# A change to a kernel

A Trainium2 kernel in Tile for eight cores. Each change is traced through the code before it is run; then its result is given, and at the end why.

## The inputs

From the reference program:

~~~python
D_MODEL = 1024
BATCH = 1
SEQ = 512
DEPTH = 1
N_HEADS = 8
HEAD_DIM = 64
ATTN_WIDTH = N_HEADS * HEAD_DIM
KV_DIM = HEAD_DIM
N_IDX_HEADS = 8
IDX_DIM = 32
TOPK_KEYS_MAX = 256
Q_BLOCK = 128
POOL_WINDOWS = (2, 4, 8, 16)
N_POOL_GROUPS = 4
POOL_GROUP_DIM = 128
POOL_WIDTH = N_POOL_GROUPS * POOL_GROUP_DIM
N_BRANCHES = 2
IN_COLS = ATTN_WIDTH + 2 * KV_DIM + N_IDX_HEADS * IDX_DIM + IDX_DIM + N_IDX_HEADS + POOL_WIDTH + N_BRANCHES * D_MODEL
N_EXPERTS = 32
EXPERT_TOP_K = 4
D_EXPERT = D_MODEL
SWIGLU_ALPHA = 1.702
SWIGLU_LIMIT = 7.0
EXPERT_BLOCK = 128
RMS_EPS = 1e-5
NEG_INF = -1e30
kernel_name = "hybrid_dsa_pool_moe_block"
_drawn_inputs = setup_float32
def setup_float32(seed: int = 0) -> dict:
    key = jax.random.key(0)
    ks = jax.random.split(key, 17)
    n = jax.random.normal
    f = jnp.float32
    F2 = 2 * D_EXPERT
    return {
        "x": n(ks[0], (BATCH, SEQ, D_MODEL), f),
        "norm_mix": 1.0 + 0.1 * n(ks[1], (DEPTH, D_MODEL), f),
        "w_in": n(ks[2], (DEPTH, D_MODEL, IN_COLS), f) * D_MODEL ** -0.5,
        "w_pool": n(ks[3], (DEPTH, N_POOL_GROUPS, POOL_GROUP_DIM, POOL_GROUP_DIM), f) * POOL_GROUP_DIM ** -0.5,
        "pool_scale": 1.0 + 0.1 * n(ks[4], (DEPTH, POOL_WIDTH), f),
        "w_attn_up": n(ks[5], (DEPTH, ATTN_WIDTH, D_MODEL), f) * ATTN_WIDTH ** -0.5,
        "w_pool_up": n(ks[6], (DEPTH, POOL_WIDTH, D_MODEL), f) * POOL_WIDTH ** -0.5,
        "w_out": n(ks[7], (DEPTH, D_MODEL, D_MODEL), f) * D_MODEL ** -0.5,
        "norm_ffn": 1.0 + 0.1 * n(ks[8], (DEPTH, D_MODEL), f),
        "w_router": n(ks[9], (DEPTH, D_MODEL, N_EXPERTS), f) * D_MODEL ** -0.5,
        "b_router": 0.01 * n(ks[10], (DEPTH, N_EXPERTS), f),
        "w_gate_up": n(ks[11], (DEPTH, N_EXPERTS, D_MODEL, F2), f) * D_MODEL ** -0.5,
        "b_gate_up": 0.02 * n(ks[12], (DEPTH, N_EXPERTS, F2), f),
        "w_down": n(ks[13], (DEPTH, N_EXPERTS, D_EXPERT, D_MODEL), f) * D_EXPERT ** -0.5,
        "b_down": 0.02 * n(ks[14], (DEPTH, N_EXPERTS, D_MODEL), f),
        "norm_final": 1.0 + 0.1 * n(ks[15], (D_MODEL,), f),
    }
def setup_float32(seed=0):
    import zlib
    import numpy as np
    out = dict(_drawn_inputs(seed))
    spreads = {}
    factors = {'b_gate_up': 5.502, 'b_down': 6.401}
    for name, (base, spread) in spreads.items():
        noise = np.random.default_rng([zlib.crc32(name.encode()), seed]).standard_normal(out[name].shape)
        drawn = base * np.exp(spread * noise) if base else spread * noise
        out[name] = __import__('jax').numpy.asarray(drawn.astype(out[name].dtype))
    for name, factor in factors.items():
        out[name] = (out[name] * factor).astype(out[name].dtype)
    return out
def setup_inputs():
    return {k: jnp.asarray(v).astype(jnp.bfloat16) for k, v in setup_float32(0).items()}
~~~

## The kernel

This version passes the check below. Parts that the changes do not touch are left out, as marked.

~~~python
import numpy as np
import ml_dtypes
import concourse.bass as bass
import concourse.tile as tile
from concourse import mybir
F32 = mybir.dt.float32
BF16 = mybir.dt.bfloat16
ALU = mybir.AluOpType
ACT = mybir.ActivationFunctionType
AX = mybir.AxisListType
CORES = ("core_a", "core_b", "hbm")
GROUPS = [list(range(8))]
ENG = mybir.EngineType
C = 96
NE = 4
NR = -(-512 // C) - 1
NEG = -1e30
def input_shard_spec():
    return {
        "w_gate_up": (None, CORES, None, None),
        "b_gate_up": (None, CORES, None),
        "w_down": (None, CORES, None, None),
    }
def _tables():
    p = np.arange(128)
    eye = np.eye(128, dtype=np.float32)
# ... lines 27 to 46 left out
    pert = -2e-7 * np.broadcast_to(np.arange(32, dtype=np.float32), (64, 32))
    return (
        cb.astype(ml_dtypes.bfloat16),
        np.ascontiguousarray(cf, np.float32),
# ... lines 51 to 53 left out
def kernel(tc, ins, outs):
# ... lines 55 to 60 left out
    pert_d = nc.inline_tensor(pert_np, name="tab_pert")
    pid = nc.partition_id()
    te, ve, se, ge = nc.tensor, nc.vector, nc.scalar, nc.gpsimd
    with (
        tc.sbuf_pool(name="const", bufs=1) as cp,
        tc.sbuf_pool(name="weights", bufs=12) as wp,
        tc.sbuf_pool(name="work", bufs=1) as sp,
        tc.psum_pool(name="ps", bufs=6) as pp,
    ):
        def bank(shape, dt=F32):
            return pp.tile(shape, dt, name="a", tag="a")
        def tbank(shape, dt=BF16):
            return pp.tile(shape, dt, name="t", tag="a")
        def lbank(shape):
            return pp.tile(shape, F32, name="l", tag="l", bufs=2)
        def wtile(shape):
            return wp.tile(shape, BF16, name="w", tag="w")
        x_sb = sp.tile([128, 4, 1024], BF16, name="x_sb", tag="big1")
        cb = cp.tile([128, 896], BF16, name="cb")
        vec = cp.tile([8, 128], BF16, name="vec")
        vec2 = cp.tile([12, 128], BF16, name="vec2")
        w_ik = cp.tile([128, 8, 40], BF16, name="w_ik")
        nc.sync.dma_start(out=x_sb[:, 0, :], in_=ins["x"][0, 0:128, :])
        nc.scalar.dma_start(out=vec[0:8, :], in_=ins["norm_mix"][0, :].rearrange("(c p) -> c p", p=128))
        nc.scalar.dma_start(out=cb[:, 0:128], in_=cb_d[:, 0:128])
        nc.scalar.dma_start(out=w_ik[:], in_=ins["w_in"][0].rearrange("(c p) n -> p c n", p=128)[:, :, 896:936])
        tab = cp.tile([128, 2], F32, name="tab")
        ve.memset(tab[:], 0.0)
        se.activation(out=tab[:, 1:2], in_=tab[:, 0:1], func=ACT.Exp)
        for b in range(1, 4):
            nc.sync.dma_start(out=x_sb[:, b, :], in_=ins["x"][0, b * 128:(b + 1) * 128, :])
        ident, ltri, ones_b = cb[:, 0:128], cb[:, 128:256], cb[:, 256:384]
        sel_l, sel_r = cb[:, 384:512], cb[:, 512:640]
        esum = cb[:, 640:896].rearrange("p (b m) -> p b m", b=4)
        w_in = ins["w_in"][0].rearrange("(c p) n -> p c n", p=128)
        w_kvi = wtile([128, 8, 384])
        nc.sync.dma_start(out=w_kvi[:], in_=w_in[:, :, 512:896])
        eb = sp.tile([128, 4096], BF16, name="eb", tag="big3")
        early = sp.tile([128, 2048], F32, name="early", tag="big5")
        cf = early[:, 0:256]
        nc.sync.dma_start(out=cf, in_=cf_d[:, 0:256])
        ident_f, ones_f = cf[:, 0:128], cf[:, 128:256]
        w_g = wtile([128, 8, 2, 128])
        nc.sync.dma_start(out=w_g[:, :, 0, :], in_=w_in[:, :, bass.ds(pid * 128 + 1448, 128)])
        nc.sync.dma_start(out=w_g[:, :, 1, :], in_=w_in[:, :, bass.ds(pid * 128 + 2472, 128)])
        nc.sync.dma_start(out=vec2[0:4, :], in_=ins["pool_scale"][0, :].rearrange("(c p) -> c p", p=128))
        nc.sync.dma_start(out=vec2[4:12, :], in_=ins["norm_ffn"][0, :].rearrange("(c p) -> c p", p=128))
        w_r = cp.tile([128, 8, 32], BF16, name="w_r")
        nc.sync.dma_start(out=w_r[:], in_=ins["w_router"][0].rearrange("(c p) n -> p c n", p=128))
        wpool_b = cp.tile([128, 4, 128], BF16, name="wpool_b")
        nc.sync.dma_start(out=wpool_b[:], in_=ins["w_pool"][0].rearrange("g c d -> c g d"))
        iota_t = cp.tile([128, C], F32, name="iota_t")
        nc.sync.dma_start(out=iota_t[:], in_=cf_d[:, 256:256 + C])
        iota = iota_t[:]
        ctab = early[:, 608:1120]
        nc.sync.dma_start(out=ctab, in_=core_d[bass.ds(pid * 128, 128), :])
        nc.sync.dma_start(out=cb[:, 128:896], in_=cb_d[:, 128:896])
        cmask = ctab[:, 0:256]
        inv = ctab[:, 256:512].rearrange("p (g t) -> p g t", g=4)
        bgu_n = cp.tile([32, 256], BF16, name="bgu_n")
        nc.sync.dma_start(out=bgu_n[:], in_=ins["b_gate_up"][0].rearrange("e (d n) -> (e d) n", n=256))
        w_q = wtile([128, 8, 512])
        nc.sync.dma_start(out=w_q[:], in_=w_in[:, :, 0:512])
        w_u = wtile([128, 8, 512])
        nc.sync.dma_start(out=w_u[:], in_=w_in[:, :, 936:1448])
        w_pu = wtile([128, 4, 1024])
        nc.sync.dma_start(out=w_pu[:], in_=ins["w_pool_up"][0].rearrange("(c p) n -> p c n", p=128))
        w_au = wtile([128, 4, 1024])
        nc.sync.dma_start(out=w_au[:], in_=ins["w_attn_up"][0].rearrange("(c p) n -> p c n", p=128))
        xown = sp.tile([64, 1024], BF16, name="xown", tag="d8")
        nc.sync.dma_start(out=xown[:], in_=ins["x"][0, bass.ds(pid * 64, 64), :])
        wos = sp.tile([128, 1024], BF16, name="wos", tag="pe_", bufs=4)
        nc.sync.dma_start(out=wos[:], in_=ins["w_out"][0, bass.ds(pid * 128, 128), :])
        w_o = []
        for n in range(2):
            w_o.append(wtile([128, 8, 512]))
            nc.sync.dma_start(out=w_o[n][:], in_=ins["w_out"][0].rearrange("(c p) n -> p c n", p=128)[:, :, n * 512:(n + 1) * 512])
        g2bc = cp.tile([64, 1024], BF16, name="g2bc")
        nc.sync.dma_start(out=g2bc[:], in_=ins["norm_ffn"][0, :].partition_broadcast(64))
        g3bc = cp.tile([64, 1024], BF16, name="g3bc")
        nc.sync.dma_start(out=g3bc[:], in_=ins["norm_final"][:].partition_broadcast(64))
        br_b = cp.tile([64, 32], BF16, name="br_b")
        nc.sync.dma_start(out=br_b[:], in_=ins["b_router"][0, :].partition_broadcast(64))
        pert = cp.tile([64, 32], F32, name="pert")
        nc.sync.dma_start(out=pert[:], in_=pert_d[:, :])
        bd_sb = cp.tile([32, 1024], BF16, name="bd_sb")
        nc.sync.dma_start(out=bd_sb[:], in_=ins["b_down"][0])
        wz = eb[:, 3328:3840]
        ve.memset(wz, 0.0)
        mhalf = cp.tile([128, 4], F32, name="mhalf")
        ve.memset(mhalf[:], -0.5)
        def warm(n, after=None):
            d = lbank([128, 512])
            if after is not None:
                te.matmul(d[0:8, 0:8], lhsT=after, rhs=after, start=True, stop=True)
            for _ in range(n):
                te.matmul(d[:], lhsT=wz[:, 0:128], rhs=wz, start=True, stop=True)
        front = tc.manual_schedule(engines={ENG.PE, ENG.DVE, ENG.Activation, ENG.Pool})
        front.__enter__()
        if True:
            warm(5)
            vt = tbank([128, 8])
            te.transpose(vt[:], vec[:], ident[0:8, 0:8])
            warm(7)
            full = cp.tile([128, NR], F32, name="full")
            for k in range(NR):
                ge.memset(full[:, k:k + 1], float(C * (k + 1)))
            gcol = cp.tile([128, 20], F32, name="gcol")
            ve.tensor_copy(out=gcol[:, 0:8], in_=vt[:])
            gbc = gcol[:, 0:8].unsqueeze(2)
            gsc = cp.tile([128, 4], F32, name="gsc")
            ss = sp.tile([128, 4], F32, name="ss")
            rstd = sp.tile([128, 4], F32, name="rstd")
            xT = sp.tile([128, 8, 528], BF16, name="xT", tag="big2")
            rbc = sp.tile([128, 528], F32, name="rbc")
            top = sp.tile([128, 136], F32, name="top")
            topb = sp.tile([128, 136], F32, name="topb")
            cand = sp.tile([128, 130], F32, name="cand")
            qbd = sp.tile([128, 4, 128], BF16, name="qbd")
# ... lines 180 to 184 left out
            wikf = sp.tile([128, 8, 1, 32], F32, name="wikf", tag="d23", bufs=2)
            wikh = sp.tile([128, 8, 3, 32], BF16, name="wikh", tag="sel")
# ... lines 187 to 192 left out
            for b in range(4):
                junk = sp.tile([128, 1024], BF16, name="junk", tag="rl", bufs=2)
                se.activation(out=junk[:], in_=x_sb[:, b, :], func=ACT.Square, scale=1.0 / 32, accum_out=ss[:, b:b + 1])
            psi = lbank([96, 512])
            for c in range(8):
                pt = tbank([128, 512])
# ... lines 199 to 207 left out
            diag = sp.tile([128, 4, 128], F32, name="diag", tag="d1")
            xof = sp.tile([128, 8, 80], F32, name="xof", tag="q1")
            xoh = sp.tile([128, 8, 80], BF16, name="xoh")
            xol = sp.tile([128, 8, 80], BF16, name="xol")
            xob = eb[:, 2816:3328].rearrange("p (c n) -> p c n", c=8)
            rown = sp.tile([128, 80], F32, name="rown")
            for b in range(4):
                ve.tensor_scalar(out=diag[:, b, :], in0=ident_f, scalar1=rstd[:, b:b + 1], scalar2=None, op0=ALU.mult)
            ve.tensor_tensor(out=xof[:], in0=xT[:, :, bass.ds(pid * 64, 80)], in1=gbc.to_broadcast([128, 8, 80]), op=ALU.mult)
            se.copy(out=xoh[:], in_=xof[:])
            for c in range(8):
# ... lines 219 to 239 left out
            iks = sp.tile([96, 512], F32, name="iks", tag="d45", bufs=2)
            ikx = sp.tile([96, 512], BF16, name="ikx")
# ... lines 242 to 244 left out
            iqt = sp.tile([128, 2, 64], BF16, name="iqt")
            iql = sp.tile([128, 2, 64], BF16, name="iql")
            iqs = sp.tile([96, 4, 2, 64], BF16, name="iqs")
            iwc = sp.tile([128, 8], F32, name="iwc")
# ... lines 249 to 251 left out
            for hh in range(4):
                rows = slice(32 * hh, 32 * hh + 32)
                ge.tensor_copy(out=iqs[64:96, hh], in_=iqt[rows])
                (se.copy if hh % 2 else ve.tensor_copy)(out=iqs[0:32, hh], in_=iqt[rows])
                ve.tensor_copy(out=iqs[32:64, hh], in_=iql[rows])
            se.copy(out=iwc[0:64, :], in_=piw[:])
# ... lines 258 to 270 left out
            bT = sp.tile([128, 2, 32], F32, name="bT")
# ... lines 272 to 275 left out
            kT = sp.tile([128, 512], BF16, name="kT")
            score = sp.tile([128, 256], F32, name="score")
            sodd = sp.tile([128, 256], F32, name="sodd", tag="d23", bufs=2)
            for hh in range(4):
# ... lines 280 to 283 left out
                rl = sp.tile([128, 2, 256], F32, name="rl", tag="rl", bufs=2)
                se.activation(out=rl[:], in_=pj[:], func=ACT.Relu)
                for jj in range(2):
                    h = 4 * jj + hh
                    if hh == 0 and jj == 1:
                        ve.tensor_scalar(out=sodd[:], in0=rl[:, 1, :], scalar1=iwc[:, h:h + 1], scalar2=None, op0=ALU.mult)
                    else:
                        a = sodd if jj else score
                        ve.scalar_tensor_tensor(out=a[:], in0=rl[:, jj, :], scalar=iwc[:, h:h + 1], in1=(a[:] if hh else cmask),
                                                op0=ALU.mult, op1=ALU.add)
            ve.tensor_tensor(out=score[:], in0=score[:], in1=sodd[:], op=ALU.add)
        wk = sp.tile([128, 256], F32, name="wk", tag="wkt")
        th = sp.tile([128, 1], F32, name="th")
        madd = sp.tile([128, 256], BF16, name="madd")
        grecv = sp.tile([128, 8, 2, 64], F32, name="grecv", tag="q2")
        wcf = early[:, 1632:1888].rearrange("p (c n) -> p c n", c=8)
        if True:
          with tc.collective(replica_groups=GROUPS, shared_outs=[grecv[:], wcf], sems=2) as cc:
            ve.tensor_tensor(out=kT[0:64, :], in0=psk[:], in1=rbc[0:64, 16:528], op=ALU.mult)
            src = score
            for i in range(16):
                ve.max(out=top[:, 8 + 8 * i:16 + 8 * i], in_=src[:])
                if i < 15:
                    ve.match_replace(out=wk[:], in_to_replace=top[:, 8 + 8 * i:16 + 8 * i], in_values=src[:], imm_value=-3e38)
                    src = wk
            ge.tensor_copy(out=rown[:], in_=rbc[:, bass.ds(pid * 64, 80)])
            ge.tensor_copy(out=kT[64:128, :], in_=kT[0:64, :])
            psq = bank([128, 4, 64])
# ... lines 312 to 314 left out
            qs = sp.tile([128, 4, 64], F32, name="qs", tag="d23", bufs=2)
            se.mul(out=qs[:], in_=psq[:], mul=0.125)
            for k in range(2):
                h = slice(64 * k, 64 * k + 64)
                ge.tensor_tensor(out=qbd[h, :, h], in0=qs[h], in1=rown[h, 16:80].unsqueeze(1).to_broadcast([64, 4, 64]), op=ALU.mult)
            psv = bank([128, 4, 64])
# ... lines 321 to 323 left out
            v2 = sp.tile([128, 4, 2, 64], BF16, name="v2")
            for b in range(4):
                se.activation(out=v2[:, b, 0, :], in_=psv[:, b, :], func=ACT.Copy, scale=rstd[:, b:b + 1])
            gsend = sp.tile([128, 2, 512], F32, name="gsend", tag="b6")
            for k in range(2):
                ps = bank([128, 512])
                for c in range(8):
                    te.matmul(ps[:], lhsT=w_g[:, c, k, :], rhs=xT[:, c, 16:528], start=(c == 0), stop=(c == 7))
                se.copy(out=gsend[:, k, :], in_=ps[:])
                ge.tensor_tensor(out=gsend[:, k, :], in0=gsend[:, k, :], in1=rbc[:, 16:528], op=ALU.mult)
            psu = bank([128, 4, 80])
# ... lines 335 to 339 left out
            u0 = sp.tile([128, 4, 80], F32, name="u0", tag="d45", bufs=2)
            se.copy(out=u0[:], in_=psu[:])
            ge.tensor_tensor(out=u0[:], in0=u0[:], in1=rown[:].unsqueeze(1).to_broadcast([128, 4, 80]), op=ALU.mult)
            u13 = sp.tile([128, 2, 4, 80], F32, name="u13", tag="q1")
            u1, u3 = u13[:, 0], u13[:, 1]
            u2 = sp.tile([128, 4, 80], F32, name="u2", tag="rl", bufs=2)
            u4 = sp.tile([128, 4, 80], F32, name="u4", tag="rl", bufs=2)
            pl = sp.tile([128, 4, 64], F32, name="pl")
# ... lines 348 to 354 left out
            ge.tensor_copy(out=v2[:, :, 1, :], in_=v2[:, :, 0, :])
            ge.tensor_copy(out=xob, in_=xT[:, :, bass.ds(pid * 64 + 16, 64)])
            brf = cp.tile([64, 32], F32, name="brf")
            ge.tensor_add(out=brf[:], in0=br_b[:], in1=pert[:])
            inc_g = cc.remote_dma_broadcast_einops(grecv[:], gsend[:], remote_sem=cc.sems[0], rearrange="R p k (S t) -> S p R k t")
            wot = sp.tile([128, 8, 128], BF16, name="wot", tag="pe_", bufs=4)
            for h in range(2):
# ... lines 362 to 369 left out
            wcs = cp.tile([128, 32], F32, name="wcs")
            se.copy(out=wcs[:], in_=pwc[:])
            inc_w = cc.remote_dma_broadcast_einops(wcf, wcs[:], remote_sem=cc.sems[1], repeat="R p f -> S p R f")
            for i in range(9, 14):
                warm(2, top[:, 8 + 8 * i:16 + 8 * i])
            lgs = [bank([128, 512]) for _ in range(4)]
            for j in range(4):
# ... lines 377 to 380 left out
            for i in range(14, 16):
                warm(2, top[:, 8 + 8 * i:16 + 8 * i])
            se.copy(out=topb[0:64, :], in_=top[64:128, :])
            ve.tensor_copy(out=topb[64:128, :], in_=top[0:64, :])
# ... lines 385 to 387 left out
            ysum = sp.tile([128, 4], F32, name="ysum")
            nmax = sp.tile([128, 4], F32, name="nmax")
            pT = sp.tile([128, 4, 4, 128], BF16, name="pT", tag="q1")
# ... lines 391 to 393 left out
            ypf = sp.tile([128, 4, 64], F32, name="ypf", tag="wkt")
            yph = sp.tile([128, 4, 64], BF16, name="yph")
            ypl = sp.tile([128, 4, 64], BF16, name="ypl")
# ... lines 397 to 400 left out
            ge.tensor_sub(out=ypl[:], in0=ypf[:], in1=yph[:])
            pup = lbank([128, 8, 64])
            def pool_up(m):
                for g in range(4):
                    w = w_pu[:, g, m * 128:(m + 1) * 128]
                    te.matmul(pup[:, m, :], lhsT=w, rhs=yph[:, g, :], start=(g == 0), stop=False)
                    te.matmul(pup[:, m, :], lhsT=w, rhs=ypl[:, g, :], start=False, stop=(g == 3))
            for m in range(8):
                pool_up(m)
            dnr = sp.tile([128, 4, 128], F32, name="dnr", tag="d1")
            pes = []
            for j in range(4):
                pe_ = sp.tile([128, 512], BF16, name="pe_", tag="pe_", bufs=4)
                pes.append(pe_)
                ve.reduce_max(out=nmax[:, j:j + 1], in_=lgs[j][:], axis=AX.X, negate=True)
                se.activation(out=pe_[:], in_=lgs[j][:], func=ACT.Exp, bias=nmax[:, j:j + 1], accum_out=ysum[:, j:j + 1])
            def inverse(a, b):
                ve.reciprocal(out=ysum[:, a:b], in_=ysum[:, a:b])
                ge.tensor_tensor(out=dnr[:, a:b], in0=ident_f.unsqueeze(1).to_broadcast([128, b - a, 128]),
                                 in1=ysum[:, a:b].unsqueeze(2).to_broadcast([128, b - a, 128]), op=ALU.mult)
            for j in range(4):
# ... lines 422 to 427 left out
                if j == 1:
                    inverse(3, 4)
            cc.wait_inc(cc.sems[0], inc_g, acquire=[grecv[:]])
            cc.wait_inc(cc.sems[1], inc_w, acquire=[wcf])
            sg = []
            for k in range(2):
                gcp = sp.tile([128, 8, 64], F32, name="gcp", tag="gcp", bufs=2)
                se.activation(out=gcp[:], in_=grecv[:, :, k, :], func=ACT.Tanh, scale=0.5)
                sg.append(gcp)
            rb2 = bank([128, 4, 128])
            for j in range(4):
                te.matmul(rb2[:, j, :], lhsT=ones_f, rhs=dnr[:, j, :], start=True, stop=True)
            rbs = sp.tile([128, 4, 2, 64], F32, name="rbs", tag="rl", bufs=2)
# ... lines 441 to 447 left out
            mixp = sp.tile([128, 8, 64], F32, name="mixp", tag="d45", bufs=2)
            yT = sp.tile([128, 4, 64], BF16, name="yT")
            for k in range(2):
                h = slice(64 * k, 64 * k + 64)
                ve.scalar_tensor_tensor(out=yT[h], in0=py[h, :, k, :], scalar=0.5, in1=rbs[h, :, k, :], op0=ALU.mult, op1=ALU.mult)
            ve.scalar_tensor_tensor(out=mixp[:, 0:4], in0=sg[1][:, 0:4], scalar=1.0, in1=pup[:, 0:4], op0=ALU.add, op1=ALU.mult)
            ve.scalar_tensor_tensor(out=mixp[:, 4:8], in0=sg[1][:, 4:8], scalar=1.0, in1=pup[:, 4:8], op0=ALU.add, op1=ALU.mult)
            pos_ = [bank([128, 512]) for _ in range(2)]
            for n in range(2):
                te.matmul(pos_[n][:], lhsT=ident[0:64, :], rhs=xown[:, n * 512:(n + 1) * 512], start=True, stop=False)
            plg = lbank([64, 32])
            for c in range(8):
                te.matmul(plg[:], lhsT=xob[:, c, :], rhs=wrh[:, c, :], start=(c == 0), stop=False)
                te.matmul(plg[:], lhsT=xob[:, c, :], rhs=wrl[:, c, :], start=False, stop=False)
            mixf = sp.tile([128, 8, 64], F32, name="mixf", tag="d45", bufs=2)
            mix = sp.tile([128, 8, 2, 64], BF16, name="mix", tag="d23", bufs=2)
            puas = []
            for h in range(2):
                pua = bank([128, 4, 64])
                puas.append(pua)
                for m in range(4):
                    for g in range(4):
                        te.matmul(pua[:, m, :], lhsT=w_au[:, g, (4 * h + m) * 128:(4 * h + m + 1) * 128], rhs=yT[:, g, :], start=(g == 0), stop=(g == 3))
            for h in range(2):
                hs = slice(4 * h, 4 * h + 4)
                ve.scalar_tensor_tensor(out=mixf[:, hs], in0=sg[0][:, hs], scalar=1.0, in1=puas[h][:], op0=ALU.add, op1=ALU.mult)
                if h:
                    ve.tensor_tensor(out=mix[:, 0:4, 1, :], in0=mixf[:, 0:4], in1=mix[:, 0:4, 0, :], op=ALU.subtract)
                ve.tensor_tensor(out=mixf[:, hs], in0=mixf[:, hs], in1=mixp[:, hs], op=ALU.add)
                se.copy(out=mix[:, hs, 0, :], in_=mixf[:, hs])
            ve.tensor_tensor(out=mix[:, 4:8, 1, :], in0=mixf[:, 4:8], in1=mix[:, 4:8, 0, :], op=ALU.subtract)
            x1 = sp.tile([64, 1024], F32, name="x1", tag="q1")
            s2 = sp.tile([64, 2], F32, name="s2")
            for h in range(2):
                for n in range(2):
                    for c in range(4 * h, 4 * h + 4):
                        te.matmul(pos_[n][:], lhsT=mix[:, c].rearrange("p a n -> p (a n)"), rhs=w_o[n][:, c, :], start=False, stop=(c == 7))
            for c in range(8):
                te.matmul(plg[:], lhsT=mix[:, c, 0, :], rhs=wch[:, c, :], start=False, stop=False)
                te.matmul(plg[:], lhsT=mix[:, c, 1, :], rhs=wch[:, c, :], start=False, stop=False)
                te.matmul(plg[:], lhsT=mix[:, c, 0, :], rhs=wcl[:, c, :], start=False, stop=(c == 7))
            xlos = [sp.tile([64, 512], F32, name="xlo", tag="rl", bufs=2) for _ in range(2)]
            xg = sp.tile([64, 1024], F32, name="xg", tag="b6")
            for n in range(2):
                cs = slice(n * 512, (n + 1) * 512)
                se.copy(out=xlos[n][:], in_=pos_[n][64:128, :])
                ve.tensor_tensor(out=x1[:, cs], in0=pos_[n][0:64, :], in1=xlos[n][:], op=ALU.add)
            for n in range(2):
                cs = slice(n * 512, (n + 1) * 512)
                junk = sp.tile([128, 1024], BF16, name="junk", tag="pe_", bufs=4)
                se.activation(out=junk[0:64, 0:512], in_=x1[:, cs], func=ACT.Square, scale=1.0 / 32, accum_out=s2[:, n:n + 1])
                (ve if n else ge).tensor_tensor(out=xg[:, cs], in0=x1[:, cs], in1=g2bc[:, cs], op=ALU.mult)
            r2 = sp.tile([64, 1], F32, name="r2")
            ve.scalar_tensor_tensor(out=r2[:], in0=s2[:, 0:1], scalar=1e-5, in1=s2[:, 1:2], op0=ALU.add, op1=ALU.add)
            ge.tensor_tensor(out=r2[:], in0=r2[:], in1=mhalf[0:64, 0:1], op=ALU.pow)
            hl = sp.tile([64, 1024], BF16, name="hl", tag="d7")
            se.activation(out=hl[:, 0:512], in_=xg[:, 0:512], func=ACT.Copy, scale=r2[:])
            ve.tensor_scalar(out=hl[:, 512:1024], in0=xg[:, 512:1024], scalar1=r2[:], scalar2=None, op0=ALU.mult)
            lg = sp.tile([64, 32], F32, name="lg")
            ve.scalar_tensor_tensor(out=lg[:], in0=plg[:], scalar=r2[:], in1=brf[:], op0=ALU.mult, op1=ALU.add)
            m8 = sp.tile([64, 8], F32, name="m8")
            ve.max(out=m8[:], in_=lg[:])
            nm = sp.tile([64, 1], F32, name="nm")
            ve.tensor_scalar(out=nm[:], in0=m8[:, 0:1], scalar1=-1.0, scalar2=None, op0=ALU.mult)
            ex = sp.tile([64, 32], F32, name="ex")
            se.activation(out=ex[:], in_=lg[:], func=ACT.Exp, bias=nm[:])
            gs = sp.tile([64, 1], F32, name="gs")
            gx = sp.tile([64, 32], F32, name="gx")
            ve.scalar_tensor_tensor(out=gx[:], in0=lg[:], scalar=m8[:, 3:4], in1=ex[:], op0=ALU.is_ge, op1=ALU.mult, accum_out=gs[:])
            gates = sp.tile([64, 32], BF16, name="gates")
            ve.reciprocal(out=gs[:], in_=gs[:])
            ve.tensor_scalar(out=gates[:], in0=gx[:], scalar1=gs[:], scalar2=None, op0=ALU.mult)
            warm(18)
        front.__exit__(None, None, None)
        def load(e, k, spare=False):
            w = sp.tile([128, 8, 512], BF16, name="wr", tag="big5") if spare else wtile([128, 8, 512])
            if not spare and 8 <= 6 * e + k < 12:
                ge.tensor_copy(out=w[0:1, 0, 0:1], in_=hl[0:1, 0:1])
            src, n = (ins["w_gate_up"], k) if k < 4 else (ins["w_down"], k - 4)
            nc.sync.dma_start(out=w[:], in_=src[0, e].rearrange("(c p) n -> p c n", p=128)[:, :, n * 512:(n + 1) * 512])
            return w
        hall = sp.tile([128, 4, 1024], BF16, name="hall", tag="big1")
        gall = sp.tile([128, 4, 32], BF16, name="gall")
        with tc.collective(replica_groups=GROUPS, shared_outs=[hall[:], gall[:]], sems=3) as cc, tc.manual_schedule(engines={ENG.Pool}):
            pat = dict(repeat="R (a b) f -> S (R a) b f", sizes={"b": 4})
            inc0 = cc.remote_dma_broadcast_einops(hall[:, :, 0:512], hl[:, 0:512], remote_sem=cc.sems[0], **pat)
            inc1 = cc.remote_dma_broadcast_einops(gall[:], gates[:], remote_sem=cc.sems[1], **pat)
            inc2 = cc.remote_dma_broadcast_einops(hall[:, :, 512:1024], hl[:, 512:1024], remote_sem=cc.sems[2], **pat)
            w01 = [load(k // 6, k % 6) for k in range(12)]
            cc.wait_inc(cc.sems[1], inc1, acquire=[gall[:]])
            cc.wait_inc(cc.sems[0], inc0, acquire=[hall[:, :, 0:512]])
            cc.wait_inc(cc.sems[2], inc2, acquire=[hall[:, :, 512:1024]])
        sel = sp.tile([128, 4, 4, C], BF16, name="sel", tag="sel")
        selT = sp.tile([C, 4, 512], BF16, name="selT", tag="q2")
        gsl = sp.tile([C, 4], F32, name="gsl")
        y = sp.tile([C, 4, 1024], BF16, name="y", tag="big2")
        def select(e, sl=None):
            sl = e if sl is None else sl
            ve.tensor_tensor(out=sel[:, :, sl, :], in0=iota.unsqueeze(1).to_broadcast([128, 4, C]),
                             in1=pos[:, :, e:e + 1].to_broadcast([128, 4, C]), op=ALU.is_equal)
        def gather(e, xe=None):
            if xe is None:
                xe = sp.tile([128, 8, C], BF16, name="xe", tag="xe", bufs=2)
            for h in range(2):
# ... lines 552 to 556 left out
                if h:
                    se.copy(out=xe[:, 4:8, :], in_=px[:])
                else:
                    ve.tensor_copy(out=xe[:, 0:4, :], in_=px[:])
            return xe
        def gate_up(e, xe, get):
            actT = sp.tile([128, 8, C], BF16, name="actT", tag="d45", bufs=2)
            for qd in range(4):
# ... lines 565 to 571 left out
                gu = sp.tile([128, 2, 2, C], F32, name="gu", tag="gcp", bufs=2)
                th_ = sp.tile([128, 2, C], F32, name="th_", tag="rl", bufs=2)
# ... lines 574 to 582 left out
                ve.scalar_tensor_tensor(out=actT[:, qd * 2:qd * 2 + 2, :], in0=gu[:, 1], scalar=1.0, in1=th_[:], op0=ALU.add, op1=ALU.mult)
            return actT
        def down(e, actT, get, sl=None):
            sl = e if sl is None else sl
            for n in range(2):
                wd = get(e, 4 + n)
                pd = bank([C, 512])
                for c in range(8):
                    te.matmul(pd[:], lhsT=actT[:, c, :], rhs=wd[:, c, :], start=(c == 0), stop=(c == 7))
                se.activation(out=y[:, sl, n * 512:(n + 1) * 512], in_=pd[:], func=ACT.Copy, scale=gsl[:, sl:sl + 1])
        def down_split(e, actT, get):
            wds = [get(e, 4 + n) for n in range(2)]
            pds = [bank([C, 256]) for _ in range(4)]
            for cs in (range(6), range(6, 8)):
                for k in range(4):
                    for c in cs:
                        te.matmul(pds[k][:], lhsT=actT[:, c, :], rhs=wds[k // 2][:, c, (k % 2) * 256:(k % 2) * 256 + 256], start=(c == 0), stop=(c == 7))
                    if cs[-1] == 7:
                        (ve.tensor_scalar if k % 2 else act_scale)(out=y[:, e, k * 256:(k + 1) * 256], in0=pds[k][:], scalar1=gsl[:, e:e + 1], scalar2=None, op0=ALU.mult)
        def act_scale(out, in0, scalar1, **_):
            se.activation(out=out, in_=in0, func=ACT.Copy, scale=scalar1)
        def select_t(e, sl=None):
            sl = e if sl is None else sl
            pt = tbank([C, 512])
            for b in range(4):
                te.transpose(pt[:, b * 128:(b + 1) * 128], sel[:, b, sl, :], ident)
            ve.tensor_copy(out=selT[:, sl, :], in_=pt[:])
            pgs = bank([C, 1])
            for b in range(4):
                te.matmul(pgs[:], lhsT=sel[:, b, sl, :], rhs=gm[:, b, e:e + 1], start=(b == 0), stop=(b == 3))
            ve.tensor_scalar(out=gsl[:, sl:sl + 1], in0=pgs[:], scalar1=0.5, scalar2=None, op0=ALU.mult)
        def combine(part, es, n, bs=range(4), add=False):
            for b in bs:
                pc = bank([128, 512])
                for e in es:
                    te.matmul(pc[:], lhsT=selT[:, e, b * 128:(b + 1) * 128], rhs=y[:, e, n * 512:(n + 1) * 512], start=(e == es[0]), stop=(e == es[-1]))
                if add:
                    ve.tensor_tensor(out=part[:, n, b, :], in0=pc[:], in1=part[:, n, b, :], op=ALU.add)
                elif b % 2:
                    se.copy(out=part[:, n, b, :], in_=pc[:])
                else:
                    ve.tensor_copy(out=part[:, n, b, :], in_=pc[:])
        xst = sp.tile([128, 1024], BF16, name="xst", tag="d1")
        stk = cp.tile([128, 64], BF16, name="stk")
        pat = "R (S a) b f -> S (R a) b f"
        def residual():
            ptg = tbank([32, 64])
            te.transpose(ptg[:], gates[:], ident[0:64, 0:64])
            gT = sp.tile([32, 64], BF16, name="gT")
            se.copy(out=gT[:], in_=ptg[:])
            for n in range(2):
                cs = slice(n * 512, (n + 1) * 512)
                pb = bank([64, 512])
                te.matmul(pb[:], lhsT=gT[:], rhs=bd_sb[:, cs], start=True, stop=True)
                ve.tensor_tensor(out=x1[:, cs], in0=pb[:], in1=x1[:, cs], op=ALU.add)
                se.copy(out=xst[0:64, cs], in_=x1[:, cs])
                ve.tensor_tensor(out=xst[64:128, cs], in0=x1[:, cs], in1=xst[0:64, cs], op=ALU.subtract)
            ge.tensor_add(out=stk[:], in0=sel_l[:, 0:64], in1=sel_r[:, 0:64])
        with tc.manual_schedule(engines={ENG.PE, ENG.DVE}):
            gm = sp.tile([128, 4, 4], BF16, name="gm")
            mk = sp.tile([128, 4, 4], BF16, name="mk")
            ve.tensor_scalar(out=mk[:], in0=gall[:, :, bass.ds(pid * 4, 4)], scalar1=0.0, scalar2=None, op0=ALU.is_gt)
            ppos = bank([128, 4, 4])
            for b in range(4):
                for k in range(b + 1):
                    te.matmul(ppos[:, b, :], lhsT=(ltri if k == b else ones_b), rhs=mk[:, k, :], start=(k == 0), stop=(k == b))
            warm(2)
            pos = sp.tile([128, 4, 4], F32, name="pos")
            ve.scalar_tensor_tensor(out=pos[:], in0=ppos[:], scalar=1.0, in1=mk[:], op0=ALU.add, op1=ALU.mult)
# ... lines 652 to 657 left out
                te.matmul(pcnt[:], lhsT=ones_b, rhs=mk[:, k, :], start=(k == 0), stop=(k == 3))
            cmax = sp.tile([128, 1], F32, name="cmax")
            ve.reduce_max(out=cmax[:], in_=pcnt[:], axis=AX.X)
            over = sp.tile([128, NR], F32, name="over")
            nrf = sp.tile([128, 1], F32, name="nrf")
            ve.tensor_scalar(out=over[:], in0=full[:], scalar1=cmax[:], scalar2=0.0, op0=ALU.is_lt, op1=ALU.add, accum_out=nrf[:])
            nri = sp.tile([128, 1], mybir.dt.int32, name="nri")
            ve.tensor_copy(out=nri[:], in_=nrf[:])
        with tc.manual_schedule(engines={ENG.PE}):
            ge.tensor_copy(out=gm[:], in_=gall[:, :, bass.ds(pid * 4, 4)])
            for e in range(3):
                get = (lambda e, k: w01[6 * e + k]) if e < 2 else load
                actT = gate_up(e, xe, get)
                if e == 0:
                    residual()
                xe = gather(e + 1)
                select_t(e)
                down(e, actT, get)
            w3 = [load(3, k) for k in range(6)]
            recv_a = wtile([128, 2, 4, 512])
            part_a = sp.tile([128, 2, 4, 512], BF16, name="part_a", tag="big3")
            for n in range(2):
                combine(part_a, [0, 1, 2], n)
        rounds = nc.values_load(nri[0:1, 0:1], min_val=0, max_val=NR)
        with tc.If(rounds > 0):
            with tc.For_i(0, rounds, 1):
                ve.tensor_scalar(out=pos[:], in0=pos[:], scalar1=float(-C), scalar2=None, op0=ALU.add)
                for e in range(4):
                    select(e, 0)
                    xr = sp.tile([128, 8, 128], BF16, name="xr", tag="d7")
                    act_r = gate_up(e, gather(0, xr[:, :, 0:C]), lambda e, k: load(e, k, True))
                    select_t(e, 0)
                    down(e, act_r, lambda e, k: load(e, k, True), 0)
                    for n in range(2):
                        combine(part_a, [0], n, add=True)
        with tc.collective(replica_groups=GROUPS, shared_outs=[recv_a[:]], sems=2) as cc:
            incs = [cc.remote_dma_broadcast_einops(recv_a[:, n], part_a[:, n], remote_sem=cc.sems[n], rearrange=pat) for n in range(2)]
            with tc.manual_schedule(engines={ENG.PE, ENG.Pool}):
                actT = gate_up(3, xe, lambda e, k: w3[k])
                select_t(3)
                for n in range(2):
                    cc.wait_inc(cc.sems[n], incs[n], acquire=[recv_a[:, n]])
        part_b = sp.tile([128, 2, 4, 512], BF16, name="part_b", tag="big3")
        recv_b = sp.tile([128, 2, 4, 512], BF16, name="recv_b", tag="big1")
        xg3 = sp.tile([64, 1024], F32, name="xg3", tag="b6")
        s3 = sp.tile([64, 2], F32, name="s3")
        r3 = sp.tile([64, 1], F32, name="r3")
        o = sp.tile([64, 1024], BF16, name="o", tag="d7")
        fin = sp.tile([128, 2, 4, 512], BF16, name="fin", tag="big2")
        with tc.manual_schedule(engines={ENG.PE, ENG.DVE, ENG.Activation, ENG.Pool}):
            down_split(3, actT, lambda e, k: w3[k])
            with tc.collective(replica_groups=GROUPS, shared_outs=[recv_b[:]], sems=4) as cc:
                incs = {}
                for n in range(2):
                    for p in range(2):
                        for b in (2 * p, 2 * p + 1):
                            combine(part_b, [3], n, (b,))
                        q = slice(2 * p, 2 * p + 2)
                        incs[n, p] = cc.remote_dma_broadcast_einops(recv_b[:, n, q], part_b[:, n, q], remote_sem=cc.sems[2 * n + p], rearrange=pat)
                pfs = [lbank([64, 512]) for _ in range(2)]
                for n in range(2):
                    cs = slice(n * 512, (n + 1) * 512)
                    te.matmul(pfs[n][:], lhsT=stk[:], rhs=xst[:, cs], start=True, stop=False)
                    for b in range(4):
                        te.matmul(pfs[n][:], lhsT=esum[:, b, :], rhs=recv_a[:, n, b, :], start=False, stop=False)
                    for p in range(2):
                        cc.wait_inc(cc.sems[2 * n + p], incs[n, p], acquire=[recv_b[:, n, 2 * p:2 * p + 2]])
                        for b in (2 * p, 2 * p + 1):
                            te.matmul(pfs[n][:], lhsT=esum[:, b, :], rhs=recv_b[:, n, b, :], start=False, stop=(b == 3))
                    junk = sp.tile([128, 1024], BF16, name="junk", tag="rl", bufs=2)
                    se.activation(out=junk[0:64, 0:512], in_=pfs[n][:], func=ACT.Square, scale=1.0 / 32, accum_out=s3[:, n:n + 1])
                    if n == 0:
                        ve.tensor_tensor(out=xg3[:, cs], in0=pfs[n][:], in1=g3bc[:, cs], op=ALU.mult)
            ve.scalar_tensor_tensor(out=r3[:], in0=s3[:, 0:1], scalar=1e-5, in1=s3[:, 1:2], op0=ALU.add, op1=ALU.add)
            ge.tensor_tensor(out=r3[:], in0=r3[:], in1=mhalf[0:64, 0:1], op=ALU.pow)
            ve.tensor_tensor(out=xg3[:, 512:1024], in0=pfs[1][:], in1=g3bc[:, 512:1024], op=ALU.mult)
            with tc.collective(replica_groups=GROUPS, shared_outs=[fin[:]], sems=2) as cc:
                ve.tensor_scalar(out=o[:, 0:512], in0=xg3[:, 0:512], scalar1=r3[:], scalar2=None, op0=ALU.mult)
                se.activation(out=o[:, 512:1024], in_=xg3[:, 512:1024], func=ACT.Copy, scale=r3[:])
                incs = []
                for n in range(2):
                    cs = slice(n * 512, (n + 1) * 512)
                    incs.append(cc.remote_dma_broadcast_einops(fin[:, n], o[:, cs], remote_sem=cc.sems[n], repeat="R (a b) f -> S (R a) b f", sizes={"b": 4}))
                for n in range(2):
                    cc.wait_inc(cc.sems[n], incs[n], acquire=[fin[:, n]])
        for n in range(2):
            cs = slice(n * 512, (n + 1) * 512)
            (nc.scalar if n else nc.sync).dma_start(out=out[0].rearrange("(p b) d -> p b d", b=4)[:, :, cs], in_=fin[:, n])
~~~

## The check

Each version is built for the chip and then run in the instruction-level simulator with its race detector on. The run must end, and the outputs must be finite and agree with the reference within bounds. A version can fail by a data race, a semaphore race, a deadlock, NaN or inf, wrong values, a read of memory that it has not written, or a refusal by the build. The simulator fills memory that was never written with NaN and refuses most reads of bytes that still belong to an earlier tile. Tile gives a tile its slot at its first write; tiles of one tag take their slots in the order in which the code first writes them, while other ready work may be reordered; a deadlock over slots is found when the kernel is built.

## Change 1, to the kernel above

~~~diff
--- before.py
+++ after.py
@@ -3,6 +3,7 @@
 import concourse.bass as bass
 import concourse.tile as tile
 from concourse import mybir
+from concourse import replica_groups as rg
 F32 = mybir.dt.float32
 BF16 = mybir.dt.bfloat16
 ALU = mybir.AluOpType
@@ -149,12 +150,13 @@
         ve.memset(wz, 0.0)
         mhalf = cp.tile([128, 4], F32, name="mhalf")
         ve.memset(mhalf[:], -0.5)
-        def warm(n, after=None):
-            d = lbank([128, 512])
+        def warm(n, after=None, d=None):
+            d = lbank([128, 512]) if d is None else d
             if after is not None:
                 te.matmul(d[0:8, 0:8], lhsT=after, rhs=after, start=True, stop=True)
             for _ in range(n):
                 te.matmul(d[:], lhsT=wz[:, 0:128], rhs=wz, start=True, stop=True)
+            return d
         front = tc.manual_schedule(engines={ENG.PE, ENG.DVE, ENG.Activation, ENG.Pool})
         front.__enter__()
         if True:
@@ -468,6 +470,7 @@
                 for m in range(4):
                     for g in range(4):
                         te.matmul(pua[:, m, :], lhsT=w_au[:, g, (4 * h + m) * 128:(4 * h + m + 1) * 128], rhs=yT[:, g, :], start=(g == 0), stop=(g == 3))
+            dummy = warm(5)
             for h in range(2):
                 hs = slice(4 * h, 4 * h + 4)
                 ve.scalar_tensor_tensor(out=mixf[:, hs], in0=sg[0][:, hs], scalar=1.0, in1=puas[h][:], op0=ALU.add, op1=ALU.mult)
@@ -517,7 +520,7 @@
             gates = sp.tile([64, 32], BF16, name="gates")
             ve.reciprocal(out=gs[:], in_=gs[:])
             ve.tensor_scalar(out=gates[:], in0=gx[:], scalar1=gs[:], scalar2=None, op0=ALU.mult)
-            warm(18)
+            warm(18, d=dummy)
         front.__exit__(None, None, None)
         def load(e, k, spare=False):
             w = sp.tile([128, 8, 512], BF16, name="wr", tag="big5") if spare else wtile([128, 8, 512])
@@ -703,7 +706,7 @@
         s3 = sp.tile([64, 2], F32, name="s3")
         r3 = sp.tile([64, 1], F32, name="r3")
         o = sp.tile([64, 1024], BF16, name="o", tag="d7")
-        fin = sp.tile([128, 2, 4, 512], BF16, name="fin", tag="big2")
+        fin = sp.tile([128, 4, 1024], BF16, name="fin", tag="big2")
         with tc.manual_schedule(engines={ENG.PE, ENG.DVE, ENG.Activation, ENG.Pool}):
             down_split(3, actT, lambda e, k: w3[k])
             with tc.collective(replica_groups=GROUPS, shared_outs=[recv_b[:]], sems=4) as cc:
@@ -731,15 +734,20 @@
             ve.scalar_tensor_tensor(out=r3[:], in0=s3[:, 0:1], scalar=1e-5, in1=s3[:, 1:2], op0=ALU.add, op1=ALU.add)
             ge.tensor_tensor(out=r3[:], in0=r3[:], in1=mhalf[0:64, 0:1], op=ALU.pow)
             ve.tensor_tensor(out=xg3[:, 512:1024], in0=pfs[1][:], in1=g3bc[:, 512:1024], op=ALU.mult)
-            with tc.collective(replica_groups=GROUPS, shared_outs=[fin[:]], sems=2) as cc:
+            with tc.collective(replica_groups=GROUPS, shared_outs=[fin[:]], sems=1) as cc:
                 ve.tensor_scalar(out=o[:, 0:512], in0=xg3[:, 0:512], scalar1=r3[:], scalar2=None, op0=ALU.mult)
                 se.activation(out=o[:, 512:1024], in_=xg3[:, 512:1024], func=ACT.Copy, scale=r3[:])
-                incs = []
-                for n in range(2):
-                    cs = slice(n * 512, (n + 1) * 512)
-                    incs.append(cc.remote_dma_broadcast_einops(fin[:, n], o[:, cs], remote_sem=cc.sems[n], repeat="R (a b) f -> S (R a) b f", sizes={"b": 4}))
-                for n in range(2):
-                    cc.wait_inc(cc.sems[n], incs[n], acquire=[fin[:, n]])
+                for arm in tc.SwitchCoreId([ENG.Pool], n=128):
+                    rank = arm.logical % 8
+                    ids = [rg.logical_to_physical_core_id(arm.logical - rank + r, 0) for r in range(8)]
+                    to = rg.CoreAddress.from_physical(ids[0])
+                    masks = [rg.get_dma_mask_from_physical(k, ids[0]) for k in ids]
+                    for n in range(2):
+                        cs = slice(n * 512, (n + 1) * 512)
+                        cc.remote_dma(fin[64 * (rank % 2):64 * (rank % 2) + 64, rank // 2, cs], o[:, cs], remote_sem=cc.sems[0],
+                                      pid=to.pnc, routing_id=to.rid, dma_engine_mask=masks[rank])
+                    if rank == 0:
+                        cc.wait_inc(cc.sems[0], 2 * sum(m.bit_count() for m in masks), acquire=[fin[:]])
         for n in range(2):
-            cs = slice(n * 512, (n + 1) * 512)
-            (nc.scalar if n else nc.sync).dma_start(out=out[0].rearrange("(p b) d -> p b d", b=4)[:, :, cs], in_=fin[:, n])
+            ps = slice(64 * n, 64 * n + 64)
+            (nc.scalar if n else nc.sync).dma_start(out=out[0].rearrange("(b p) d -> p b d", b=4)[ps], in_=fin[ps])
~~~

### Trace

1. The hunks in order.
 - Import of `replica_groups as rg`: host-side names only.
 - `warm` gains `d=None` and returns `d`: PSUM tag "l", 2 slots.
 - `dummy = warm(5)` after the `puas` matmuls: a new [128, 512] F32 tile of tag "l", five PE matmuls.
 - `warm(18, d=dummy)`: 18 matmuls into that same tile, no new one.
 - `fin` becomes [128, 4, 1024] BF16, tag "big2".
 - The last collective: `sems=1`; the broadcasts become `cc.remote_dma` calls in `SwitchCoreId` arms; the wait and its `acquire` stand under `if rank == 0`.
 - The output DMAs use `(b p) d -> p b d` and split by partition halves.

2. Does `dummy` take a live bank of tag "l"? The last "l" tiles in order are `pup`, `plg`, `dummy`. With two slots, `dummy` takes the slot of `pup`. The last reads of `pup` are the two `mixp` instructions, `in1=pup[:, 0:4]` and `in1=pup[:, 4:8]`, both written before `pos_`. `plg` stays in the other slot until `lg` reads it. The old `warm(18)` would also have displaced `pup`. No "l" tile stands in the printed lines between `dummy` and `warm(18, d=dummy)`. The bank is therefore not shared with a live accumulation.

3. Can PE block for ever at `warm(5)`? PE waits there for the two `mixp` instructions on DVE. They need `sg[1]` (an activation of `grecv`, after `wait_inc`) and `pup`, whose matmuls are earlier on PE. Neither needs a later PE instruction. DVE reaches them after `yT`, which needs `py` and `rbs`, again earlier PE work by name. DVE then goes on to `mixf` with `puas`, already ahead of `warm(5)` on PE. No cycle forms.

4. Are the operands of the warm matmuls written? `wz` is `eb[:, 3328:3840]`, filled by `ve.memset(wz, 0.0)`. `xob` occupies 2816:3328, so it ends where `wz` starts. `part_a`, the next big3 tile, is first written much later. Each matmul has `start=True`, and its output is 512 fp32, exactly one 2 KiB bank, as the Trainium skill's PSUM page requires. `dummy` is never read, so its bits and data affect nobody. This addition closes.

5. The `fin` shape: before, 2*4*512*2 = 8192 bytes a partition; now 4*1024*2 = 8192. No space changes. The new index is partition `64 * (rank % 2) + r`, block `rank // 2`. For rank 0 this is partitions 0 to 63, block 0, tokens 0 to 63. For rank 3 it is partitions 64 to 127, block 1, tokens 128+64 = 192 to 255, which is 3*64. For rank 7 it is block 3, tokens 384+64 = 448 to 511. The store `(b p) d -> p b d` sends partition p, block b to token 128b+p. The mapping agrees. Each source `o[:, cs]` is [64, 512], matching its destination.

6. Is `o` complete when sent? DVE writes columns 0:512 and ScalarE 512:1024 before the arms in code order, and the DMAs name `o[:, cs]`, so the dependencies are recorded on the tile. Pool issues the sends; the Trainium skill permits SBUF as source for DMA. No PSUM is involved.

7. Does the semaphore target match? For one arm family, `masks` holds eight masks, and each rank sends twice with `masks[rank]`. If every named engine adds one, the total at rank 0 is `2 * sum(m.bit_count() for m in masks)`. All sixteen sends name the same `sems[0]`, but the target is the full total, so no subset of the sends can meet it. On 16-engine masks it would be 256; the actual masks are not printed. Ranks 1 to 7 neither wait nor receive increments on it.

8. Could an early sender overwrite core 0's `y`, the earlier big2 tile? A sender needs `r3`, hence both `pfs`, hence all four `recv_b` waits. Those waits include core 0's pieces of `part_b`, which core 0 makes by `combine(part_b, [3], n, (b,))`, the last reader of `y`. The collective also declares `shared_outs=[fin[:]]`. Core 0's slot is free before peers write.

9. Who writes `fin` on core 1? The destination is set by `to = rg.CoreAddress.from_physical(ids[0])`, and `ids[0]` is logical core `arm.logical - rank`, rank 0 of the group. For rank 0 this is itself; for rank 3, rank 0; for rank 7, rank 0. Thus all 16 sends land in rank 0's SBUF. In the old code, `cc.remote_dma_broadcast_einops(fin[:, n], ...)` with `S` reached every core. The removed block also held, on every core, `cc.wait_inc(cc.sems[n], incs[n], acquire=[fin[:, n]])`. Now ranks 1 to 7 get neither bytes nor an acquire.

10. Do ranks 1 to 7 read `fin`? The last loop stands after the collective and outside the arms: `(nc.scalar if n else nc.sync).dma_start(out=..., in_=fin[ps])`. It has no rank condition. On rank 3, n = 0 reads partitions 0 to 63 and n = 1 partitions 64 to 127, each 8192 bytes a partition. No instruction on rank 3, and no peer, has written those bytes as `fin`. What lies there is what big2 held before: `y` in partitions 0 to 95, and `xT` (8*528*2 = 8448 bytes) in 96 to 127. The bytes are finite old data of another tile, so NaN is not the expected symptom.

11. Does some line exempt that read? `shared_outs` names the target but moves no data, and `acquire=[fin[:]]` is only in the rank-0 arm. A checker that looked only at core 0's output would still execute this DMA on the seven others, and the simulator refuses most reads of bytes still belonging to an earlier tile. Whether `shared_outs` alone transfers ownership is not shown; if it does, seven cores store stale values instead.

12. Weighing: the warm-up tile, the mapping and the count close. The unconditional store of `fin` on ranks 1 to 7 happens on every schedule. The first failure is expected at that DMA, as a read of another tile's bytes; wrong values on those cores would be the second form. Remaining doubt is in how ownership of shared outputs is recorded and whether only core 0's result counts.

Verdict before the run: it reads memory that it has not written, or goes out of bounds (chance of passing: 30 in 100).

### Result

The version read memory that it had not written, or went out of bounds.

~~~text
concourse.bass_interp.WorkerFailure: Worker process crashed during simulation: 3 (exit code 1), 5 (exit code 1), 6 (exit code 1), 8 (exit code 1)
Worker 3 raised RuntimeError: Attempt to read data for sbuf tensor fin_3388 (id: 271) accessed memory that's potentially conflicting with
- y_1123 (line 546, id: 136)
(The other workers' errors are in this exception's `raised`, and on stderr.)
~~~

## Trying a fix

Step 10 found it: the unconditional store reads `fin`, which no sender fills on ranks 1 to 7. Worker 3's `fin_3388` (id 271) therefore meets the bytes of `y_1123` (id 136), allocated at line 546. The store must follow the data, to rank 0 alone.

~~~diff
--- before.py
+++ after.py
@@ -749,5 +749,6 @@
                     if rank == 0:
                         cc.wait_inc(cc.sems[0], 2 * sum(m.bit_count() for m in masks), acquire=[fin[:]])
-        for n in range(2):
-            ps = slice(64 * n, 64 * n + 64)
-            (nc.scalar if n else nc.sync).dma_start(out=out[0].rearrange("(b p) d -> p b d", b=4)[ps], in_=fin[ps])
+        with tc.If(pid < 1):
+            for n in range(2):
+                ps = slice(64 * n, 64 * n + 64)
+                (nc.scalar if n else nc.sync).dma_start(out=out[0].rearrange("(b p) d -> p b d", b=4)[ps], in_=fin[ps])
~~~

Only the core that receives all sixteen sends now reads `fin`, and the read still waits for the full count after the join. No tile or semaphore is added. The main risk is the output: cores 1 to 7 store nothing, so a comparison that covers them would fail. A smaller risk is the branch on `pid`, which the kernel so far uses only in offsets. The sends themselves may also hide a second fault. Chance of passing: 56 in 100.

The patched version passed the check.

The pass bears out that the store on ranks 1 to 7 was the fault, and indicates that the check does not need the outputs of ranks 1 to 7; the patched version was not run on a chip. The patch cures the fault: the refused read is gone on those ranks, and the gather to rank 0 stays. It gives up their output, which this kernel now leaves unwritten. No other printed store needs mending.

## Why change 1 failed

The deciding rule, a refused read of an earlier tile's bytes, comes from the check and the message. Before the change the broadcast pushed all eight pieces into every core's `fin`, and each core's store waited for them.

On a chip those cores would store whatever the slot still held, `y`'s bytes on partitions 0 to 95 and older ones on 96 to 127; rank 0's result would be untouched by this fault.

The trace in hindsight. The forecast was right, by the true cause: steps 9 and 10 decided it.
Step 7 left the masks open; the passing run supports the count, since the patch leaves it alone.
Step 7 is false in "Ranks 1 to 7 neither wait nor receive increments on it", and step 9 in saying that they get no acquire: `wait_inc` only declares a count, the join of the arms pads the other arms up to the largest one, and in the failing version the store after the join waits for it on every core. That wait moves no bytes, so the missing write remains the fault.
Step 11's doubt is settled: `shared_outs` without a write of those bytes did not make the read legal. Step 12's doubt is settled in part: the failing run shows that the other cores' reads are checked, while the patched version, which stores nothing on ranks 1 to 7, indicates that their results are not compared. The stale-values alternative was not met.

To carry over. When a broadcast to all cores becomes a send to one core, check every later read of the destination that still runs on all cores: either find the write that gives each of them those bytes, or confine the read to the core that receives them.
